# A change to a kernel

A Trainium2 kernel in raw Bass. Each change is traced through the code before it is run; then its result is given, and at the end why.

## The inputs

From the reference program:

~~~python
D_MODEL = 1024
BATCH = 1
SEQ = 256
DEPTH = 1
DEC_BATCH = 1
DEC_SEQ = 1024
PAST_LEN = 256
GRID_W = 64
D_ATT = 512
N_HEADS_ATT = 8
HEAD_DIM = 64
WIN_H = 8
WIN_W = 16
BAND_W = 2 * WIN_W
ATT_QBLOCK = 128
ATT_SCALE = HEAD_DIM ** -0.5
NEG_INF = -1e30
D_RG = 512
N_RG_BLOCKS = 8
RG_BLOCK = D_RG // N_RG_BLOCKS
CONV_W = 4
CONV_PAD_L = 2
CONV_PAD_R = 1
RG_C = 8.0
D_IN = 3 * D_ATT + 2 * D_RG
D_MIX = D_ATT + D_RG
N_KEYS = 128
N_EXPERTS = N_KEYS * N_KEYS
PEER_HEADS = 8
PEER_D_KEY = 256
PEER_D_HALF = PEER_D_KEY // 2
PEER_TOPK = 16
PEER_CHUNK = 128
RMS_EPS = 1e-6
kernel_name = "hybrid_natten_rglru_peer_diffusion_step"
_drawn_inputs = setup_inputs
def setup_inputs(seed: int = 0) -> dict:
    key = jax.random.key(seed)
    ks = jax.random.split(key, 26)
    nrm = lambda k, shape, s: jax.random.normal(k, shape, jnp.float32) * s
    lam_u = jax.random.uniform(ks[18], (DEPTH, 2, D_RG), jnp.float32, minval=0.9, maxval=0.999)
    return {
        "x_prompt": nrm(ks[0], (BATCH, SEQ, D_MODEL), 1.0),
        "x_sample": nrm(ks[1], (DEC_BATCH, DEC_SEQ, D_MODEL), 1.0),
        "c": nrm(ks[2], (DEC_BATCH, D_MODEL), 1.0),
        "cache_k": nrm(ks[3], (DEC_BATCH, DEPTH, PAST_LEN, N_HEADS_ATT, HEAD_DIM), 1.0),
        "cache_v": nrm(ks[4], (DEC_BATCH, DEPTH, PAST_LEN, N_HEADS_ATT, HEAD_DIM), 1.0),
        "state_rglru": nrm(ks[5], (DEC_BATCH, DEPTH, 2, D_RG), 0.5),
        "c_ctx": nrm(ks[6], (D_MODEL,), 1.0),
        "w_mod": nrm(ks[7], (DEPTH, D_MODEL, 6 * D_MODEL), 0.5 * D_MODEL ** -0.5),
        "b_mod": nrm(ks[8], (DEPTH, 6 * D_MODEL), 0.02),
        "norm_mix_w": 1.0 + nrm(ks[9], (DEPTH, D_MODEL), 0.02),
        "w_in": nrm(ks[10], (DEPTH, D_MODEL, D_IN), D_MODEL ** -0.5),
        "rpb": nrm(ks[11], (DEPTH, N_HEADS_ATT, 2 * WIN_H - 1, 2 * WIN_W - 1), 0.1),
        "conv_w": nrm(ks[12], (DEPTH, CONV_W, D_RG), CONV_W ** -0.5),
        "conv_b": nrm(ks[13], (DEPTH, D_RG), 0.02),
        "rg_w_a": nrm(ks[14], (DEPTH, 2, N_RG_BLOCKS, RG_BLOCK, RG_BLOCK), RG_BLOCK ** -0.5),
        "rg_b_a": nrm(ks[15], (DEPTH, 2, D_RG), 0.02),
        "rg_w_i": nrm(ks[16], (DEPTH, 2, N_RG_BLOCKS, RG_BLOCK, RG_BLOCK), RG_BLOCK ** -0.5),
        "rg_b_i": nrm(ks[17], (DEPTH, 2, D_RG), 0.02),
        "rg_lambda": jnp.log(lam_u) - jnp.log1p(-lam_u),
        "w_out": nrm(ks[19], (DEPTH, D_MIX, D_MODEL), D_MIX ** -0.5),
        "norm_ffn_w": 1.0 + nrm(ks[20], (DEPTH, D_MODEL), 0.02),
        "peer_w_q": nrm(ks[21], (DEPTH, D_MODEL, PEER_HEADS * PEER_D_KEY), D_MODEL ** -0.5),
        "peer_sub_keys": nrm(ks[22], (DEPTH, 2, N_KEYS, PEER_D_HALF), PEER_D_HALF ** -0.5),
        "peer_u": nrm(ks[23], (DEPTH, N_EXPERTS, D_MODEL), D_MODEL ** -0.5),
        "peer_v": nrm(ks[24], (DEPTH, N_EXPERTS, D_MODEL), 0.5),
        "norm_f_w": 1.0 + nrm(ks[25], (D_MODEL,), 0.02),
    }
def setup_inputs(seed=0):
    import zlib
    import numpy as np
    out = dict(_drawn_inputs(seed))
    spreads = {}
    factors = {'cache_k': 3.426,
     'cache_v': 2.861,
     'state_rglru': 6.07,
     'norm_mix_w': 2.859,
     'rpb': 8.0,
     'rg_b_a': 8.0,
     'rg_b_i': 6.837,
     'norm_ffn_w': 4.646,
     'norm_f_w': 2.803}
    for name, (base, spread) in spreads.items():
        noise = np.random.default_rng([zlib.crc32(name.encode()), seed]).standard_normal(out[name].shape)
        drawn = base * np.exp(spread * noise) if base else spread * noise
        out[name] = __import__('jax').numpy.asarray(drawn.astype(out[name].dtype))
    for name, factor in factors.items():
        out[name] = (out[name] * factor).astype(out[name].dtype)
    return out
~~~

## The kernel

This version passes the check below. Parts that the changes do not touch are left out, as marked.

~~~python
import itertools
from contextlib import ExitStack
from dataclasses import dataclass
import numpy as np
import concourse.bass as bass
from concourse import mybir
FP32 = mybir.dt.float32
FP32R = mybir.dt.float32r
BF16 = mybir.dt.bfloat16
U32 = mybir.dt.uint32
I32 = mybir.dt.int32
ALU = mybir.AluOpType
# ... lines 13 to 15 left out
D = 1024
# ... lines 17 to 24 left out
PLACE_DOTS = 24
# ... lines 26 to 34 left out
N_KEYS = 128
PEER_HEADS = 8
TOPK = 16
SLOTS = PEER_HEADS * TOPK
# ... lines 39 to 57 left out
class Chain:
    def __init__(self, engine, semaphore):
        self.engine, self.semaphore, self.n = engine, semaphore, 0
# ... lines 61 to 63 left out
    def wait(self):
        self.engine.wait_ge(self.semaphore, self.n)
# ... lines 66 to 68 left out
    def reset(self):
        self.engine.sem_clear(self.semaphore)
# ... lines 71 to 82 left out
    def sem(self, name):
        semaphore = self.stack.enter_context(self.nc.semaphore(f"{self.stage}_{name}"))
        self.semaphores.append(semaphore)
        return semaphore
    def block(self, clear=False):
# ... lines 88 to 93 left out
def modulation_and_input_norm(nc, io, keep, hT, early):
# ... lines 95 to 97 left out
    with Scope(nc, "mod") as s:
# ... lines 99 to 200 left out
        def _(pe):
            pe.wait_ge(ident_ready, 1)
            for t in range(TILES):
                pe.wait_ge(scaled_dve, t // 2 + 1) if t % 2 else pe.wait_ge(scaled_act, t // 2 + 1)
                for half, copied in enumerate((copied_act, copied_dve)):
# ... lines 206 to 271 left out
    at = slice(g.at, g.at + g.tokens)
# ... lines 273 to 277 left out
        last = nc.tensor.matmul(row_ps[g * MOD_ROWS:(g + 1) * MOD_ROWS, :], keep["silu"][:, k, :], slab(k),
                                start=(k < 4), stop=(k >= 4), tile_position=(0, g * MOD_ROWS))
# ... lines 280 to 284 left out
class Table:
    def __init__(self, tables, n, dtype):
        self.split = CONTEXT_GATHER * SLOTS
        latent = (GATHER_TILES - CONTEXT_GATHER) * SLOTS
        at = 4 * self.split + PLACE_DOTS + n * latent
        self.context = tables[:, n * self.split:(n + 1) * self.split].bitcast(dtype)
        self.latent = tables[:, at:at + latent].bitcast(dtype)
    def cut(self, lo, hi):
        return self.context[:, lo:hi] if hi <= self.split else self.latent[:, lo - self.split:hi - self.split]
    def latent_from(self, lo, count):
        return self.latent[:, lo:lo + count] if isinstance(lo, int) else self.latent[:, bass.ds(lo, count)]
KEY_RING = 4
# ... lines 297 to 303 stand in the diff
        self.row_in = [signals.sem(f"ahead_in{n}") for n in range(KEY_RING + MORE_ROWS)]
        self.dots = signals.sem("ahead_dots")
        self.keep = keep
        self.loads = [0] * (KEY_RING + MORE_ROWS)
        self.slot, self.turn, self.freed_by, self.last_use = {}, {}, {}, {}
    def rows(self, units, more=(), until=0):
# ... lines 310 to 313 left out
        for at, n in enumerate(units):
# ... lines 315 to 326 left out
class Edge:
    def __init__(self, scope, signals):
        self.u_raw = scope.sb("u_raw", [P, 2, KD, P])
        id_and_dot = scope.sb("id_and_dot", [P, 2, 2, KEYS_PER_ROUND], I32)
        self.u_id = id_and_dot[:, 0, :, :]
        self.dot = id_and_dot[:, 1, :, :].bitcast(FP32)
        self.act_row = scope.sb("act_row", [P, SLOTS])
# ... lines 334 to 338 left out
        self.g_first = signals.sem("edge_g_first")
        self.g_half = signals.sem("edge_g_half")
        self.g_rest = signals.sem("edge_g_rest")
def gather_keys(nc, io, ahead, pool, n):
    row, landed = ahead.slot[n]
    if n in ahead.freed_by:
        pool.wait_ge(ahead.dots, ahead.freed_by[n])
# ... lines 346 to 348 left out
def key_dot(nc, ahead, dve, n):
    row, landed = ahead.slot[n]
    dve.wait_ge(landed, ahead.turn[n])
    nc.vector.tensor_tensor_reduce(out=row, in0=row, in1=ahead.x[:, n // SLOTS - ahead.first, :], scale=1.0, scalar=0.0,
                                   op0=ALU.mult, op1=ALU.add, accum_out=ahead.keep["dot"][:, n:n + 1])\
      .then_inc(ahead.dots, 1)
# ... lines 355 to 374 left out
def factor_weigh(nc, keep, val, queries, dve):
    dve.wait_ge(queries.gelu_ready, 1)
    share = keep["share"].cut(0, CONTEXT_GATHER * SLOTS)
    nc.vector.tensor_tensor(share, keep["dot"][:, 0:CONTEXT_GATHER * SLOTS], share, ALU.mult)\
      .then_inc(val.factor_ready, CONTEXT_GATHER)
def factor_turn(nc, keep, val, pe, k, ps):
    pe.wait_ge(val.factor_ready, k + 1)
    nc.tensor.transpose(ps[:, 0:P], keep["share"].cut(k * SLOTS, (k + 1) * SLOTS), keep["ident"][:, :])\
# ... lines 383 to 389 left out
def gather_values(nc, io, keep, val, pool, k, q):
# ... lines 391 to 393 left out
    for t in range(4):
        at, slot = k * P + 4 * q + t, m % VALUE_GROUPS
        nc.gpsimd.indirect_dma_start(
            out=val.rows[slot][:, t, :], out_offset=None, in_=io["v_rows"].rearrange("a b n -> (a b) n"),
# ... lines 398 to 455 left out
def projection_and_rg_lru(nc, io, keep, g, hT, fused, v, early, ahead=None, units=(), spare=None, front=None):
    w_mod = io["w_mod"].rearrange("(j p) n -> p j n", p=P)
    context = g is CTX
    NT, TILES_G, CH = g.tokens, g.tiles, g.chunks
    C = len(CH)
# ... lines 461 to 469 left out
    RING = 2 * C
    with Scope(nc, f"proj_{g.name}") as s:
# ... lines 472 to 577 left out
        def _(pe):
# ... lines 579 to 625 left out
            for slot in range(SLOTS_PER_SLAB):
                gate_products(*tile_at(SLOTS_PER_SLAB * SLABS + slot))
                for u in v_units(slot):
# ... lines 629 to 633 left out
                    else:
                        pe.wait_ge(v_taken, u - RING + 1)
# ... lines 636 to 649 left out
        def _(act):
# ... lines 651 to 667 left out
            def copy_v(_, slot):
                for u in v_units(slot):
                    t, half = u % TILES_G, u // TILES_G
                    act.wait_ge(v_made, u + 1)
                    if WIDE_DOTS and u == 2 * FRONT_TILES:
                        act.wait_ge(ahead.dots, WIDE_DOTS)
# ... lines 674 to 736 left out
        def _(dve):
# ... lines 738 to 760 left out
            def dots(count):
# ... lines 762 to 788 left out
            def tile(ct, is_last):
# ... lines 790 to 812 left out
                if context:
                    edge = (NT - 1, 0)
# ... lines 815 to 839 left out
def attention(nc, io, keep, g, fused, v, catT, early, ahead=None, units=(), carried=()):
# ... lines 841 to 854 left out
    with Scope(nc, f"att_{g.name}") as s:
# ... lines 856 to 873 left out
        v_in = s.sem("v_in")
# ... lines 875 to 892 left out
        if not context:
            @block.sync
            def _(sp):
                sp.dma_start(v_ctx[:, :, :], io["v_ctx"].rearrange("l p n -> p l n")).then_inc(v_in, 16)
# ... lines 897 to 917 left out
        def _(pe):
# ... lines 919 to 943 left out
            def weigh(i):
# ... lines 945 to 950 left out
                for c, (at, w) in enumerate(chunks):
                    for half in range(2):
                        cut = slice((2 * j + half) * HD, (2 * j + half + 1) * HD)
                        if at < width:
                            values = v[0:w, at // P + key0 // P, cut]
                        else:
                            values = v[:, at // P, cut] if context else v_ctx[:, (at - width) // P, cut]
# ... lines 958 to 975 left out
            for i in range(len(STEPS)):
# ... lines 977 to 982 left out
                if i == 1 and not context:
                    pe.wait_ge(v_in, 16)
# ... lines 985 to 989 left out
        def _(act):
# ... lines 991 to 997 left out
            def move(i, half):
                n, j = STEPS[i]
                h, width = 2 * i + half, QUERIES[n][3]
                keys = parts(width)
# ... lines 1002 to 1026 left out
        def _(dve):
# ... lines 1028 to 1031 left out
            def dots(i):
# ... lines 1033 to 1094 left out
def out_projection(nc, io, keep, g, catT, scratch, ahead=None, units=(), queries=None):
# ... lines 1096 to 1098 left out
    with Scope(nc, f"out_{g.name}") as s:
# ... lines 1100 to 1207 left out
        def _(act):
# ... lines 1209 to 1229 left out
            if queries:
                made = keep["dot"][:, 0:CONTEXT_GATHER * SLOTS]
                act.wait_ge(ahead.dots, CONTEXT_GATHER * SLOTS)
                nc.scalar.activation(made, made, ACT.Gelu).then_inc(queries.gelu_ready, 1)
        @block.vector
        def _(dve):
            nc.vector.memset(eps[:, :], EPS).then_inc(eps_ready, 1)
            dots_left = list(units)
            def dots(count):
# ... lines 1239 to 1305 left out
def query_product(nc, q_ps, slab, ct, h2T, at, width, halfway=None):
    for k in range(KD):
        last = nc.tensor.matmul(q_ps[:, 0:width], slab[:, k, ct * P:(ct + 1) * P], h2T[:, k, at:at + width],
                                start=(k == 0), stop=(k == KD - 1))
# ... lines 1310 to 1312 left out
def routing(nc, io, keep, g, h2T, scratch, routes, ahead=None, val=None, early=None, queries=None, front=None):
# ... lines 1314 to 1316 left out
    C = len(CH)
# ... lines 1318 to 1329 left out
    with Scope(nc, f"route_{g.name}") as s:
# ... lines 1331 to 1405 left out
        def _(pe):
            values_left = list(val.units) if val else []
            def values(count):
# ... lines 1409 to 1411 left out
            for a in range(SLABS):
# ... lines 1413 to 1416 left out
                for c, at, width, tiles, turn0 in chunks(a):
# ... lines 1418 to 1420 left out
                    for ct in range(4 if not made_before else 0):
# ... lines 1422 to 1427 left out
                        query_product(nc, q_ps[ct], slab[:, a % 2, :, :], ct, h2T, g.at + at, width,
                                      lambda: values(taken // 2)).then_inc(q_made, 1)
# ... lines 1430 to 1528 left out
        def _(pool):
            values_left = list(val.units) if val else []
            def values(count):
# ... lines 1532 to 1691 left out
def place_weights(nc, io, keep, scratch, routes, ahead, edge):
    first, second, weight = routes
    UNITS = PEER_HEADS // 2 * LATENT_TILES
    BATCH, BATCHES = 4, 4
# ... lines 1696 to 1700 left out
    with Scope(nc, "place") as s:
# ... lines 1702 to 1760 left out
        def _(pool):
            def gather_late(rows):
                for i in rows:
# ... lines 1764 to 1768 left out
                    nc.gpsimd.indirect_dma_start(
                        out=late_row[i % LATE_RING], out_offset=None, in_=io["v_rows"].rearrange("a b n -> (a b) n"),
                        in_offset=bass.IndirectOffsetOnAxis(ap=keep["value_id"].cut(at, at + 1), axis=0))\
                      .then_inc(edge.late_in[i % LATE_RING], 16)
# ... lines 1773 to 1777 left out
            def body(t, m, before):
                for n in KEYS[KEY_RING + PLACE_DOTS * before // TOTAL:KEY_RING + PLACE_DOTS * (before + 1) // TOTAL]:
                    gather_keys(nc, io, ahead, pool, n)
                if before % 2:
                    gather_late(range(LATE_RING + 2 * before - 2, LATE_RING + 2 * before + 2))
            walk(body)
        @block.vector
        def _(dve):
# ... lines 1786 to 1802 left out
            def body(t, m, before):
                for b in range(BATCHES):
                    at = m * STEP + b * BATCH
                    if before:
                        dve.wait_ge(made, BATCHES * (before - 1) + b + 1)
                    if made_by_act(before, b):
                        nc.vector.tensor_tensor(
                            hot[:, b, 1, :, :], keep["iota"][:, :].unsqueeze(1).broadcast_to([P, BATCH, N_KEYS]),
                            cols[:, t, 1, at:at + BATCH].unsqueeze(2).broadcast_to([P, BATCH, N_KEYS]), ALU.is_equal)\
                          .then_inc(hot_ready, 1)
                    elif b in SCALED_BY_ACT:
                        nc.vector.tensor_tensor(
                            hot[:, b, :, :, :],
                            keep["iota"][:, :].unsqueeze(1).unsqueeze(1).broadcast_to([P, 2, BATCH, N_KEYS]),
                            cols[:, t, 0:2, at:at + BATCH].unsqueeze(3).broadcast_to([P, 2, BATCH, N_KEYS]),
                            ALU.is_equal).then_inc(hot_ready, 1)
                    else:
                        nc.vector.tensor_tensor(
                            hot[:, b, 1, :, :], keep["iota"][:, :].unsqueeze(1).broadcast_to([P, BATCH, N_KEYS]),
                            cols[:, t, 1, at:at + BATCH].unsqueeze(2).broadcast_to([P, BATCH, N_KEYS]), ALU.is_equal)
                        for k in range(BATCH):
                            last = nc.vector.tensor_scalar(
                                hot[:, b, 0, k, :], keep["iota"][:, :], cols[:, t, 0, at + k:at + k + 1],
                                cols[:, t, 2, at + k:at + k + 1], ALU.is_equal, ALU.mult)
                        last.then_inc(dve_ready, 1)
                if before == 0:
                    dve.wait_ge(edge.x_in[0], 16)
                for n in KEYS[PLACE_DOTS * before // TOTAL:PLACE_DOTS * (before + 1) // TOTAL]:
                    key_dot(nc, ahead, dve, n)
            walk(body)
        @block.tensor
        def _(pe):
# ... lines 1835 to 1839 left out
            nc.tensor.transpose(v_ps[:, 0:P], keep["share"].cut((CONTEXT_GATHER - 1) * SLOTS, CONTEXT_GATHER * SLOTS),
                                keep["ident"][:, :]).then_inc(factor_turned, 1)
            def late_products(g):
                pe.wait_ge(column_ready, g + 1)
                for i in range(4 * g, 4 * g + 4):
                    pe.wait_ge(edge.late_in[i % LATE_RING], 16 * (i // LATE_RING) + 16)
# ... lines 1846 to 1852 left out
            def body(t, m, before):
                for b in range(BATCHES):
                    if b == 2 and before % 2 and before < LATE_STEPS:
                        late_products(before // 2)
                    if b in SCALED_BY_ACT:
                        pe.wait_ge(scaled, 2 * before + SCALED_BY_ACT.index(b) + 1)
                        if made_by_act(before, b):
                            pe.wait_ge(hot_ready, 2 * before + SCALED_BY_ACT.index(b) + 1)
                    else:
                        pe.wait_ge(dve_ready, 2 * before + SCALED_BY_DVE.index(b) + 1)
                    if before:
                        pe.wait_ge(placed, BATCHES * (before - 1) + b + 1)
                    for k in range(BATCH):
                        last = nc.tensor.matmul(ps[b][:, k * N_KEYS:(k + 1) * N_KEYS], hot[:, b, 0, k, :],
                                                hot[:, b, 1, k, :], start=True, stop=True)
                    last.then_inc(made, 1)
            walk(body)
        @block.scalar
        def _(act):
# ... lines 1872 to 1886 left out
            def late_values(before):
                if before % 2 == 0 and before // 2 + 1 < LATE_GROUPS:
                    factor_column(before // 2 + 1)
                if before == LATE_STEPS:
                    act.wait_ge(values_done, LATE_GROUPS)
                    nc.scalar.dma_start(keep["acc"][:, :, :].rearrange("p t n -> p (t n)").rearrange("p (k n) -> p k n", k=KD),
                                        scratch["h2T"]).then_inc(edge.h2_in, 16)
# ... lines 1894 to 1898 left out
                if before == LATE_STEPS + 2:
                    act.wait_ge(late_stored, 64)
                    for n in range(2):
                        nc.scalar.dma_start(edge.u_raw[:, n, :, :], io["uT"][n]).then_inc(edge.u_in[n], 16)
            def scale_batch(t, m, before, b):
                at = m * STEP + b * BATCH
                act.wait_ge(hot_ready, 2 * before + SCALED_BY_ACT.index(b) + 1)
                for k in range(BATCH):
# ... lines 1907 to 1909 left out
            def make_batch(t, m, before, b):
                act.wait_ge(made, BATCHES * (before - 1) + b + 1)
                for k in range(BATCH):
                    own = m // 2 * BATCH + k
# ... lines 1914 to 1917 left out
                for k in range(BATCH):
                    own, at = m // 2 * BATCH + k, m * STEP + b * BATCH + k
# ... lines 1920 to 1922 left out
            def copy_batches(step, batches):
                t, m = step // STEPS, step % STEPS
                for b in batches:
                    act.wait_ge(made, BATCHES * step + b + 1)
                    nc.scalar.activation(tokens_in_grid(t, m * STEP + b * BATCH),
                                         ps[b][:, :].rearrange("p (t r e) -> p r e t", t=BATCH, e=2), ACT.Copy)\
                      .then_inc(placed, 1)
            def body(t, m, before):
                scale_batch(t, m, before, 0)
                if before:
                    copy_batches(before - 1, (2, 3))
                late_values(before)
                make_batch(t, m, before, 2) if made_by_act(before, 2) else scale_batch(t, m, before, 2)
                if m == 0 and t >= 2:
                    act.wait_ge(stored[t % 2], 16 * (t // 2))
                copy_batches(before, (0, 1))
            walk(body)
            copy_batches(TOTAL - 1, (2, 3))
            act.wait_ge(placed, DENSE_TILES * PER_TILE)
            nc.scalar.dma_start(half_target(1, FIRST_PAIRS, N_KEYS // 2), half_grid(1, FIRST_PAIRS, N_KEYS // 2))\
              .then_inc(edge.g_rest, 16)
        @block.sync
        def _(sp):
            sp.dma_start(ahead.x[:, 0, :], scratch["h2"][0]).then_inc(edge.x_in[0], 16)
# ... lines 1947 to 1950 left out
            sp.dma_start(half_target(0, 0, N_KEYS // 2), half_grid(0, 0, N_KEYS // 2)).then_inc(edge.g_half, 16)
            sp.wait_ge(placed, DENSE_TILES * PER_TILE)
            sp.dma_start(half_target(1, 0, FIRST_PAIRS), half_grid(1, 0, FIRST_PAIRS)).then_inc(edge.g_first, 16)
            sp.wait_ge(stored[0], 32)
            sp.wait_ge(stored[1], 16)
def experts(nc, io, keep, scratch, ahead, edge):
    ROUNDS, PAIR = N_KEYS // 2, 2
    TOK = DENSE_TILES * P
    LATENT_GATHER = GATHER_TILES - CONTEXT_GATHER
# ... lines 1960 to 1966 stand in the diff
    FINAL_ORDER = STORED_TILES + [SUMMED_TILE] + list(range(DENSE_TILES))
    with Scope(nc, "exp") as s:
        with Scope(nc, "exp_final") as last_rows:
            final_row = last_rows.sb("row", [P, 12, D])
# ... lines 1971 to 1976 left out
        with Scope(nc, "exp_whole") as first:
            v_whole = [first.sb(f"v{parity}", [P, PAIR, D]) for parity in range(2)]
            w_whole = [first.sb(f"w{parity}", [P, PAIR, TOK]) for parity in range(2)]
        v = [[s.sb(f"v_hi{parity}", [P, PAIR, D], FP32R)] for parity in range(2)]
        w = [[s.sb(f"w_hi{parity}", [P, PAIR, TOK], FP32R)] for parity in range(2)]
# ... lines 1982 to 1984 left out
        u_first, u_id, dot, act_row = edge.u_raw, edge.u_id, edge.dot, edge.act_row
        key_row, xs = ahead.row, (ahead.x[:, 0, :], keep["second_x"])
# ... lines 1987 to 1997 left out
        stored_rows = {t: spare_rows[2 * n:2 * n + 2] for n, t in enumerate(STORED_TILES)}
        factor = s.sb("factor", [P, SLOTS])
        factorT = s.sb("factorT", [P, P])
        hot = s.sb("hot", [P, 2, 4, QUAD])
        value_row = s.sb("value_row", [P, VALUE_RING, D])
        more_row = s.sb("more_row", [P, 2, D])
        with Scope(nc, "exp_v") as raw:
            v_raw = [raw.sb(f"raw{parity}", [P, PAIR, D]) for parity in range(2)]
        for parity in range(2):
            v[parity].append(s.sb(f"v_lo{parity}", [P, PAIR, D], FP32R))
        for parity in range(2):
            w[parity].append(s.sb(f"w_lo{parity}", [P, PAIR, TOK], FP32R))
        a_ps = [s.psum(f"a_ps{n}", [P, SLAB]) for n in range(2)]
        o_ps = [s.psum(f"o_ps{n}", [P, 2, SLAB]) for n in range(2)]
        v_ps = s.psum("v_ps", [P, D])
        x_hi_ready = s.sem("x_hi_ready")
        xT_ready = s.sem("xT_ready")
# ... lines 2015 to 2022 stand in the diff
        v_hi_ready = s.sem("v_hi_ready")
        v_ready = s.sem("v_ready")
        a_made = s.sem("a_made")
        hidden_ready = s.sem("hidden_ready")
# ... lines 2027 to 2031 left out
        x_in = edge.x_in
        key_slots = [key_row[:, n, :] for n in range(RING)] + freed_rows + [more_row[:, n, :] for n in range(2)]
        key_in = [s.sem(f"key_in{n}") for n in range(BATCH)]
        wide_in = [s.sem(f"wide_in{n}") for n in range(WIDE)]
        value_in = [s.sem(f"value_in{n}") for n in range(2)]
        dots = s.sem("dots")
# ... lines 2038 to 2051 left out
        x2_ready = s.sem("x2_ready")
        squared = s.sem("squared")
        root_ready = s.sem("root_ready")
        rstd_ready = s.sem("rstd_ready")
        y_ready = s.sem("y_ready")
# ... lines 2057 to 2062 stand in the diff
            if t < DENSE_TILES:
                return acc[:, t, :]
            return out[:, :] if t == SUMMED_TILE else stored_rows[t][0]
        def mixed_row(t):
            if t < DENSE_TILES:
                return key_row[:, t, :]
            return keep["second_x"] if t == SUMMED_TILE else stored_rows[t][1]
        def has_key(n):
            return not isinstance(n, int) or n < N_KEYS
# ... lines 2072 to 2078 stand in the diff
                body(FIRST + TURN * k, 0, "both", k + 1, 0)
                body(FIRST + TURN * k + 1, 1, "both", None, 1)
                with engine.Fori(1, TURN // 2) as i:
                    body(FIRST + TURN * k + 2 * i, 0, "both", None, 2 * i)
                    body(FIRST + TURN * k + 2 * i + 1, 1, "both", None, 2 * i + 1)
            body(LAST, 0, "last", LATENT_GATHER, 0)
            body(LAST + 1, 1, "last", None, 1)
            with engine.Fori(1, FIRST // 2 - 1) as i:
                body(LAST + 2 * i, 0, "last", None, 2 * i)
                body(LAST + 2 * i + 1, 1, "last", None, 2 * i + 1)
            body(ROUNDS - 2, 0, "last", None, FIRST - 2)
            body(ROUNDS - 1, 1, "last", None, FIRST - 1)
            body(ROUNDS, 0, "end", LATENT_GATHER + 1, None)
        def at_least(r, n):
# ... lines 2093 to 2111 stand in the diff
            return u_first[:, e, :, :] if isinstance(n, int) and n < PAIR else u_in_lo[:, e, :, :]
        def value_groups(r, mode):
            if mode in ("both", "last"):
                return [2 * r - 2 * FIRST + i for i in range(2)]
            return []
        def value_turns(r, mode):
            if mode in ("both", "last"):
                return [r - FIRST, r - FIRST]
            return []
        @block.sync
        def _(sp):
# ... lines 2123 to 2127 left out
            def body(r, parity, mode, tile, _):
                if mode == "end":
                    load_rows()
                    return
                if tile == 0:
                    sp.dma_start(xs[1], scratch["h2"][1]).then_inc(x_in[1], 16)
                def load_g():
                    if at_least(r, 1):
                        sp.wait_ge(weighted, 2 * r)
                    else:
                        sp.wait_ge(edge.g_half, 16)
                        sp.wait_ge(edge.g_first, 16)
                    sp.dma_start(g_raw[:, :, :, :], scratch["g"][r].rearrange("a t h e n -> a (t h) e n")).then_inc(g_in, 16)
                if mode == "keys":
                    if at_least(r, 1):
                        load_g()
                    load_u(2 * r + 2, 0)
                    load_u(2 * r + 3, 1)
                    if not at_least(r, 1):
# ... lines 2147 to 2160 stand in the diff
                    sp.wait_ge(edge.g_rest, 16)
                if tile is not None and tile >= 2:
                    store(tile - 2)
                if mode == "both" and tile is not None and tile + 1 < LATENT_GATHER:
                    sp.wait_ge(dots, SLOTS * tile + RING)
                    sp.dma_start(xs[(tile + 1) % 2], scratch["h2"][tile + 1]).then_inc(x_in[(tile + 1) % 2], 16)
# ... lines 2167 to 2169 left out
            def load_rows():
# ... lines 2171 to 2173 left out
                for t in STORED_TILES:
                    if t == STORED_TILES[-1]:
                        sp.wait_ge(dots, SLOTS * LATENT_GATHER + HALF_SLOTS + RING)
# ... lines 2177 to 2185 left out
            walk(sp, body)
            for n, t in enumerate(FINAL_ORDER):
# ... lines 2188 to 2191 left out
        def _(pe):
            pe.sem_inc(a_made, 2)
            pe.sem_inc(values_done, 2)
            def body(r, parity, mode, tile, _):
                groups = list(zip(range(4), value_groups(r, mode), value_turns(r, mode)))
                first = tile is not None
                def values(count):
                    for _ in range(min(count, len(groups))):
                        i, m, turn = groups.pop(0)
                        pe.wait_ge(hot_ready, m + 1)
                        pe.wait_ge(value_in[i % 2], 64 * turn + 64)
                        for t in range(4):
                            for half in range(2):
                                mm = nc.tensor.matmul(
                                    v_ps[QUAD * t:QUAD * (t + 1), half * SLAB:(half + 1) * SLAB],
                                    hot[:, i % 2, t, :], value_row[:, 4 * (i % 2) + t, half * SLAB:(half + 1) * SLAB],
# ... lines 2208 to 2210 left out
                if mode != "end":
                    for e in range(PAIR):
# ... lines 2213 to 2215 left out
                        for k in range(KD):
                            if isinstance(r, int) and n == 0:
# ... lines 2218 to 2223 left out
                        if e == 0 and groups and tile is not None:
# ... lines 2225 to 2230 left out
                                                           factor[:, 0:HALF_SLOTS], keep["ident"][:, :], start=True, stop=True)
                            turn.then_inc(factor_turned, 1)
                if at_least(r, 1):
                    g = r - 1
# ... lines 2235 to 2242 stand in the diff
                    for t in range(DENSE_TILES):
                        pe.wait_ge(added, DENSE_TILES * (g + 1) + t - 1)
                        for e in range(PAIR):
                            for part, xp in () if whole else ((0, 0), (0, 1), (1, 0)):
                                for c in range(2):
                                    mm = nc.tensor.matmul(
                                        o_ps[t % 2][:, c, :], w[1 - parity][part][:, e, t * P:(t + 1) * P],
                                        v[1 - parity][xp][:, e, c * SLAB:(c + 1) * SLAB],
                                        start=(e == 0 and part == 0 and xp == 0), stop=(e == 1 and part == 1))
                            for c in range(2) if whole else ():
                                mm = nc.tensor.matmul(
                                    o_ps[t % 2][:, c, :], w_whole[1 - parity][:, e, t * P:(t + 1) * P],
                                    v_whole[1 - parity][:, e, c * SLAB:(c + 1) * SLAB], start=(e == 0), stop=(e == 1))
                        mm.then_inc(o_made, 1)
                        if t % 2:
                            values(1)
            walk(pe, body)
        @block.scalar
        def _(act):
# ... lines 2262 to 2264 left out
            act.sem_inc(v_hi_ready, PAIR * FIRST)
            act.sem_inc(w_hi_ready, PAIR * FIRST)
# ... lines 2267 to 2273 left out
            act.wait_ge(edge.h2_in, 16)
            for k in range(KD):
                nc.scalar.activation(xT[0][:, k, :], h2T[:, k, :], ACT.Copy).then_inc(x_hi_ready, 1)
            split_u(1, 1, 0)
            nc.scalar.activation(act_row[:, 0:PLACE_DOTS],
                                 keep["dot"][:, CONTEXT_GATHER * SLOTS:CONTEXT_GATHER * SLOTS + PLACE_DOTS], ACT.Gelu)
            def body(r, parity, mode, tile, local):
# ... lines 2281 to 2287 stand in the diff
                    if e == 0 and tile is not None and tile >= 2:
                        take_out(tile - 2)
                    act.wait_ge(a_made, n + 1 + 2)
                    if mode == "keys":
                        if at_least(r, 1):
                            act.wait_ge(weighted, n - 1)
                    else:
                        if isinstance(r, int) and r == FIRST:
                            act.wait_ge(weighted, n - 1)
                        act.wait_ge(w_ready, n - 1 + 2)
                    nc.scalar.activation(hidden[:, e, :], a_ps[e][:, :], ACT.Gelu).then_inc(hidden_ready, 1)
                    if mode != "keys":
                        act.wait_ge(weighted, n + 1)
                        nc.scalar.activation(w[parity][0][:, e, :], hidden[:, e, :], ACT.Copy).then_inc(w_hi_ready, 1)
                        if e == 0:
                            v_hi(0)
                split_u(2 * r + 2, 0, r + 1)
                if mode != "keys":
                    v_hi(1)
# ... lines 2307 to 2313 stand in the diff
                    nc.scalar.activation(target, dot[:, parity, 0:len(keys)], ACT.Gelu).then_inc(gelu_ready, 1)
            def take_out(k):
                act.wait_ge(values_done, GROUPS * k + GROUPS + 2)
                act.wait_ge(out_stored, 16 * k + 16)
                nc.scalar.activation(out[:, :], v_ps[:, :], ACT.Copy).then_inc(out_ready, 1)
            walk(act, body)
            act.wait_ge(eps_ready, 1)
            for n, t in enumerate(FINAL_ORDER):
# ... lines 2322 to 2327 left out
        def _(pool):
            def body(r, parity, mode, tile, _):
                if mode == "end":
                    return
                c = Chain(pool, own_pool)
                keys, groups = key_units(r, mode), value_groups(r, mode)
                if keys:
                    at = keys[0] - (SLOTS - HALF_SLOTS) if mode == "last" else keys[0]
                    c.step(nc.gpsimd.tensor_copy(u_id[:, parity, 0:len(keys)],
                                                 keep["expert_id"].latent_from(at, len(keys))))
                if groups:
                    c.step(nc.gpsimd.tensor_copy(
                        v_id[:, parity, 0:4 * len(groups)],
                        keep["value_id"].latent_from(4 * groups[0], 4 * len(groups))))
# ... lines 2342 to 2354 stand in the diff
                            in_=io["u_rows"] if mode != "last" else io["v_rows"].rearrange("a b n -> (a b) n"),
                            in_offset=bass.IndirectOffsetOnAxis(ap=u_id[:, parity, j:j + 1], axis=0))\
                          .then_inc(landed, 16)
                    else:
                        if t == 0:
                            pool.wait_ge(values_done, n + 1)
                            if at_switch:
                                pool.wait_ge(dots, SLOTS - WIDE + 4 * j + 8 + RING)
                            pool.sem_inc(passed, 1)
                        nc.gpsimd.indirect_dma_start(
                            out=value_row[:, 4 * (j % 2) + t, :], out_offset=None,
                            in_=io["v_rows"].rearrange("a b n -> (a b) n"),
                            in_offset=bass.IndirectOffsetOnAxis(ap=v_id[:, parity, 4 * j + t:4 * j + t + 1], axis=0))\
                          .then_inc(value_in[j % 2], 16)
                c.reset()
            walk(pool, body)
        @block.vector
        def _(dve):
            dve.sem_inc(w_ready, 2 + PAIR * FIRST)
            dve.sem_inc(v_ready, PAIR * FIRST)
            dve.sem_inc(added, DENSE_TILES)
            dve.sem_inc(dots, RING + PLACE_DOTS)
# ... lines 2377 to 2388 left out
            def body(r, parity, mode, tile, local):
# ... lines 2390 to 2392 left out
                keys = list(zip(range(WIDE), key_units(r, mode), key_turns(r, mode)))
                groups = list(zip(range(4), value_groups(r, mode)))
                new_tile = tile is not None and (not isinstance(tile, int) or tile) and mode != "end"
                last = mode == "end"
                wide = mode == "keys"
                def dot_product():
                    if not keys:
                        return
                    j, n, turn = keys.pop(0)
# ... lines 2402 to 2404 left out
                    if j == 0 and at_least(r, 2):
# ... lines 2406 to 2410 left out
                    nc.vector.tensor_tensor_reduce(out=row, in0=row, in1=x, scale=1.0, scalar=0.0, op0=ALU.mult, op1=ALU.add,
                                                   accum_out=dot[:, parity, j:j + 1]).then_inc(dots, 1)
                def late_value(j, n, turn):
                    row, landed = key_slot(r, j, mode)
                    dve.wait_ge(landed, 16 * turn + 16)
                    at = HALF_SLOTS + BATCH * local + j
                    own_factor = factor[:, at:at + 1] if isinstance(at, int) else factor[:, bass.ds(at, 1)]
                    if j == 0 and tile is not None:
                        dve.wait_ge(factor_ready, tile)
                        nc.vector.tensor_scalar(late_sum, row, own_factor, None, ALU.mult).then_inc(dots, 1)
                    else:
                        dve.wait_ge(dots, n + RING)
                        nc.vector.scalar_tensor_tensor(late_sum, row, own_factor, late_sum, ALU.mult, ALU.add)\
                          .then_inc(dots, 1)
                def factors():
                    if new_tile:
                        k = tile - 1
                        dve.wait_ge(gelu_ready, r)
                        nc.vector.tensor_tensor(factor[:, :], act_row[:, :], keep["share"].latent_from(k * SLOTS, SLOTS),
# ... lines 2430 to 2439 left out
                def spread():
                    if not groups:
                        return
                    i, m = groups.pop(0)
                    q = 2 * local + i
# ... lines 2445 to 2448 left out
                    column = columns[:, q:q + 1] if isinstance(q, int) else columns[:, bass.ds(q, 1)]
                    four = factorT[:, 4 * q:4 * q + 4] if isinstance(q, int) else factorT[:, bass.ds(4 * q, 4)]
# ... lines 2451 to 2453 left out
                def weigh(e):
                    if not last:
# ... lines 2456 to 2458 left out
                        target = w_whole[parity][:, e, :] if wide else hidden[:, e, :]
# ... lines 2460 to 2462 left out
                def split_w(e):
                    if not last:
                        dve.wait_ge(w_hi_ready, 2 * r + e + 1)
                        nc.vector.tensor_tensor(w[parity][1][:, e, :], hidden[:, e, :], f32(w[parity][0][:, e, :]),
                                                ALU.subtract).then_inc(w_ready, 1)
                def split_v(e, back=1):
                    if back == 0 or not (isinstance(r, int) and r == FIRST):
                        side = parity if back == 0 else 1 - parity
                        split(v[side][1][:, e, :], v_raw[side][:, e, :], v[side][0][:, e, :],
                              v_hi_ready, v_ready, 2 * r - 2 * back + e)
                def next_u(e):
                    if not last and has_key(2 * r + 2 + e):
                        split_u(2 * r + 2 + e, e)
                def add_tile(back, t):
                    if at_least(r, back):
                        g = r - back
                        dve.wait_ge(o_made, DENSE_TILES * g + t + 1)
                        dve.wait_ge(added, DENSE_TILES * g + t + 1)
                        nc.vector.tensor_tensor(acc[:, t, :], o_ps[t % 2][:, :, :].rearrange("p c n -> p (c n)"),
                                                acc[:, t, :], ALU.add).then_inc(added, 1)
                if isinstance(r, int) and r == 1:
# ... lines 2484 to 2488 left out
                if mode == "last" and new_tile:
                    dve.wait_ge(pairs_ready, 2)
                DOT = dot_product
                if wide:
                    add_tile(2, DENSE_TILES - 1)
                    DOT(); DOT(); DOT(); DOT()
                    weigh(0)
                    if isinstance(r, int) and r == 0:
# ... lines 2497 to 2503 stand in the diff
                factors(); DOT()
                add_tile(2, DENSE_TILES - 1)
                if not new_tile:
                    spread()
                DOT(); split_v(0)
                if not new_tile:
                    spread()
                DOT(); weigh(0)
# ... lines 2512 to 2514 left out
                DOT(); split_w(0); spread()
                split_v(1)
                DOT(); weigh(1); DOT(); split_w(1); spread()
                DOT(); add_tile(1, 0); next_u(0); DOT(); add_tile(1, 1); next_u(1)
                if isinstance(r, int) and r == ROUNDS - 1:
                    split_v(0, 0); split_v(1, 0)
            def end(r):
# ... lines 2522 to 2528 left out
                def summed():
                    k = LATENT_GATHER - 1
                    dve.wait_ge(values_done, GROUPS * k + PAIR_GROUPS + 2)
                    dve.wait_ge(dots, SLOTS * LATENT_GATHER + HALF_SLOTS + RING)
# ... lines 2533 to 2562 left out
            walk(dve, lambda r, parity, mode, tile, local: end(r) if mode == "end" else body(r, parity, mode, tile, local))
ROOM = {"x1": (TILES, P, D), "h2T": (P, KD, DENSE_TILES * P), "g": (N_KEYS // 2, P, DENSE_TILES, 2, 2, P // 2),
        "h2": (GATHER_TILES - CONTEXT_GATHER, P, D), "gate": (P, 2, D), "ffn": (TILES, P, D)}
def program(nc, io):
    scratch = {name: nc.dram_tensor(f"scratch_{name}", shape, FP32).ap() for name, shape in ROOM.items()}
    with Scope(nc, "keep") as s:
# ... lines 2569 to 2578 left out
        tables = s.sb("tables", [P, 4 * CONTEXT_GATHER * SLOTS + PLACE_DOTS + 3 * (GATHER_TILES - CONTEXT_GATHER) * SLOTS])
        keep["expert_id"], keep["value_id"], keep["share"] = [Table(tables, n, t) for n, t in enumerate((I32, I32, FP32))]
        keep["dot"] = tables[:, 3 * CONTEXT_GATHER * SLOTS:4 * CONTEXT_GATHER * SLOTS + PLACE_DOTS]
# ... lines 2582 to 2585 left out
        with Scope(nc, "mix") as m:
            featT = m.sb("featT", [P, KD, T])
            with Scope(nc, "ahead") as a:
# ... lines 2589 to 2599 left out
                with Scope(nc, "heads_early") as e:
# ... lines 2601 to 2605 left out
                    with Scope(nc, "heads") as h:
                        fused = h.sb("fused", [P, K0 + 4, LAT.tokens])
                        units = range(CONTEXT_GATHER * SLOTS)
# ... lines 2609 to 2619 left out
        with Scope(nc, "edge") as e:
            edge = Edge(e, s)
            ahead.hold(e, CONTEXT_GATHER, 1)
            place_weights(nc, io, keep, scratch, routes, ahead, edge)
            experts(nc, io, keep, scratch, ahead, edge)
# ... lines 2625 to 2629 left out
    arrays, io = laid_out(inputs), {}
    for name, a in arrays.items():
        io[name] = nc.dram_tensor(f"in_{name}", a.shape, mybir.dt.from_np(a.dtype), kind="ExternalInput").ap()
    for name, shape in OUTPUTS.items():
        io[name] = nc.dram_tensor(f"out_{name}", shape, FP32, kind="ExternalOutput").ap()
# ... lines 2635 to 2641 left out
def laid_out(inputs):
# ... lines 2643 to 2648 left out
    for n, w in enumerate((a["rg_w_a"][0, 0], a["rg_w_i"][0, 0], a["rg_w_a"][0, 1], a["rg_w_i"][0, 1])):
# ... lines 2650 to 2679 left out
~~~

## The check

Each version is built for the chip and then run in the instruction-level simulator with its race detector on. The run must end, and the outputs must be finite and agree with the reference within bounds. A version can fail by a data race, a semaphore race, a deadlock, NaN or inf, wrong values, a read of memory that it has not written, or a refusal by the build. The simulator fills memory that was never written with NaN and refuses most reads of bytes that still belong to an earlier tile.

## Change 1, to the kernel above

~~~diff
--- before.py
+++ after.py
@@ -297,7 +297,7 @@
 MORE_ROWS = 4
 VALUE_RING = 8
 FIRST_PAIRS = 2
-KEYS_PER_ROUND = (SLOTS - PLACE_DOTS) // 8
+KEYS_PER_ROUND = 14
 LATE_RING = 6
 class Ahead:
     def __init__(self, keep, signals):
@@ -1960,7 +1960,8 @@
     BATCH, RING = 8, KEY_RING
     GROUPS = P // 4
     FIRST, TURN = 8, SLOTS // BATCH
-    WIDE = (SLOTS - PLACE_DOTS) // FIRST
+    FEW = 10
+    WIDE = (SLOTS - PLACE_DOTS - 2 * FEW) // (FIRST - 2)
     LAST = FIRST + (LATENT_GATHER - 1) * TURN
     STORED_TILES = [t for t in range(DENSE_TILES, TILES) if t != DENSE_TILES + LATENT_GATHER - 1]
     SUMMED_TILE = DENSE_TILES + LATENT_GATHER - 1
@@ -2015,8 +2016,8 @@
         zeroed = s.sem("zeroed")
         pairs_ready = s.sem("pairs_ready")
         u_in = edge.u_in
-        v_in = [s.sem(f"v_in{n}") for n in range(2)]
-        whole_in = [[s.sem(f"whole_in{parity}{e}") for e in range(PAIR)] for parity in range(2)]
+        v_in = s.sem("v_in")
+        whole_in = [s.sem(f"whole_in{parity}") for parity in range(2)]
         g_in = s.sem("g_in")
         u_hi_ready = s.sem("u_hi_ready")
         u_ready = s.sem("u_ready")
@@ -2057,6 +2058,7 @@
         y_out = s.sem("y_out")
         own_pool = s.sem("own_pool")
         block = s.block()
+        v_pairs = io["v_rows"].rearrange("p (r e) n -> p r e n", e=PAIR)
         def f32(a):
             return a.bitcast(FP32)
         def ffn_row(t):
@@ -2072,7 +2074,9 @@
         def walk(engine, body):
             body(0, 0, "keys", 0, None)
             body(1, 1, "keys", None, FIRST + 1)
-            with engine.Fori(1, FIRST // 2) as i:
+            body(2, 0, "keys", None, FIRST + 2)
+            body(3, 1, "keys", None, FIRST + 3)
+            with engine.Fori(2, FIRST // 2) as i:
                 body(2 * i, 0, "keys", None, 2 * i + FIRST)
                 body(2 * i + 1, 1, "keys", None, 2 * i + 1 + FIRST)
             for k in range(LATENT_GATHER - 1):
@@ -2093,19 +2097,21 @@
             return not isinstance(r, int) or r >= n
         def key_units(r, mode):
             if mode == "keys":
-                return [PLACE_DOTS + WIDE * r + j for j in range(WIDE)]
+                if not at_least(r, 2):
+                    return [PLACE_DOTS + FEW * r + j for j in range(FEW)]
+                return [WIDE * r - 2 * WIDE + PLACE_DOTS + 2 * FEW + j for j in range(WIDE)]
             if mode in ("both", "last"):
                 return [BATCH * r + (SLOTS - BATCH * FIRST) + j for j in range(BATCH)]
             return []
         def key_turns(r, mode):
             if mode == "keys":
-                return [r for j in range(WIDE)]
+                return [r if j < FEW else r - 2 for j in range(WIDE if at_least(r, 2) else FEW)]
             if mode in ("both", "last"):
                 return [r - FIRST for j in range(BATCH)]
             return []
         def key_slot(r, j, mode):
             if mode == "keys":
-                slots = [key_row[:, n, :] for n in range(RING)] + [value_row[:, n, :] for n in range(VALUE_RING)] + [out[:, :]]
+                slots = [key_row[:, n, :] for n in range(RING)] + [value_row[:, n, :] for n in range(VALUE_RING)] + [out[:, :], more_row[:, 1, :]]
                 return slots[j], wide_in[j]
             return key_slots[j], key_in[j]
         def raw_u(n, e):
@@ -2147,14 +2153,11 @@
                         load_g()
                     if at_least(r, 2):
                         sp.wait_ge(o_made, DENSE_TILES * (r - 1))
-                    for e in range(PAIR):
-                        n = 2 * r + e
-                        sp.dma_start(v_whole[parity][:, e, :], io["v_rows"][:, n, :]).then_inc(whole_in[parity][e], 16)
+                    sp.dma_start(v_whole[parity][:, :, :], v_pairs[:, r, :, :]).then_inc(whole_in[parity], 16)
                 else:
                     load_g()
                     sp.wait_ge(o_made, DENSE_TILES * (r - 1))
-                    for e in range(PAIR):
-                        sp.dma_start(v_raw[parity][:, e, :], io["v_rows"][:, 2 * r + e, :]).then_inc(v_in[e], 16)
+                    sp.dma_start(v_raw[parity][:, :, :], v_pairs[:, r, :, :]).then_inc(v_in, 16)
                     for e in range(PAIR):
                         load_u(2 * r + 2 + e, e)
                 if isinstance(r, int) and r == 1:
@@ -2235,8 +2238,7 @@
                     whole = mode == "keys" or isinstance(r, int) and r == FIRST
                     if whole:
                         pe.wait_ge(weighted, 2 * g + 2)
-                        for e in range(PAIR):
-                            pe.wait_ge(whole_in[1 - parity][e], 8 * g + (8 if parity == 0 else 16))
+                        pe.wait_ge(whole_in[1 - parity], 8 * g + (8 if parity == 0 else 16))
                     else:
                         pe.wait_ge(w_ready, 2 * g + 2 + 2)
                         pe.wait_ge(v_ready, 2 * g + 2)
@@ -2281,7 +2283,8 @@
                 if mode == "end":
                     return
                 def v_hi(e):
-                    act.wait_ge(v_in[e], 16 * r + 16 - 16 * FIRST)
+                    if e == 0:
+                        act.wait_ge(v_in, 16 * r + 16 - 16 * FIRST)
                     nc.scalar.activation(v[parity][0][:, e, :], v_raw[parity][:, e, :], ACT.Copy).then_inc(v_hi_ready, 1)
                 for e in range(PAIR):
                     n = 2 * r + e
@@ -2307,7 +2310,7 @@
                 split_u(2 * r + 3, 1, r + 1)
                 keys = key_units(r, mode) if mode != "last" else []
                 if keys:
-                    at = PLACE_DOTS + WIDE * r if mode == "keys" else BATCH * local
+                    at = keys[0] if mode == "keys" else BATCH * local
                     target = act_row[:, at:at + len(keys)] if isinstance(at, int) else act_row[:, bass.ds(at, len(keys))]
                     act.wait_ge(dots, keys[-1] + 1 + RING)
                     act.sem_inc(passed, 1)
@@ -2342,13 +2345,17 @@
                 c.wait()
                 at_switch = mode == "both" and isinstance(r, int) and r == FIRST
                 moves = [("key", j, n, 0) for j, n in enumerate(keys)]
-                moves += [("value", i, m, t) for i, m in enumerate(groups) for t in range(4)]
+                values = [("value", i, m, t) for i, m in enumerate(groups) for t in range(4)]
+                moves = moves[0:4] + values[0:4] + moves[4:8] + values[4:8] if at_switch else moves + values
                 for what, j, n, t in moves:
                     if what == "key":
                         row, landed = key_slot(r, j, mode)
                         if mode == "keys" and not at_least(r, 1) and j == RING:
                             pool.wait_ge(edge.g_half, 16)
-                        pool.wait_ge(dots, n + 1 + RING - len(keys) if mode != "keys" or at_least(r, 1) else n + 1)
+                        if isinstance(r, int) and r == 2 and j == WIDE - 1:
+                            pool.wait_ge(edge.g_rest, 16)
+                        since = FEW if isinstance(r, int) and r in (1, 2) else len(keys)
+                        pool.wait_ge(dots, n + 1 + RING - since if mode != "keys" or at_least(r, 1) else n + 1)
                         pool.sem_inc(passed, 1)
                         nc.gpsimd.indirect_dma_start(
                             out=row, out_offset=None,
@@ -2497,7 +2504,7 @@
                         dve.wait_ge(xT_ready, KD)
                         nc.vector.memset(acc[:, :, :], 0.0).then_inc(zeroed, 1)
                     DOT(); DOT(); DOT(); weigh(1); DOT()
-                    add_tile(1, 0); DOT(); next_u(0); DOT(); add_tile(1, 1); DOT(); next_u(1); DOT(); add_tile(1, 2); DOT()
+                    add_tile(1, 0); DOT(); next_u(0); DOT(); add_tile(1, 1); DOT(); next_u(1); DOT(); add_tile(1, 2); DOT(); DOT()
                     return
                 if not (isinstance(r, int) and r == FIRST):
                     add_tile(2, DENSE_TILES - 2)
~~~

### Trace

1. The diff in order.
 - `KEYS_PER_ROUND` becomes 14 (it was 104 // 8 = 13), which sets the width of `u_id` and `dot`.
 - `FEW = 10` is new, and `WIDE` = (128 - 24 - 20) // 6 = 14.
 - `v_in` becomes one semaphore, and `whole_in` becomes one per parity.
 - `v_pairs` is a view of `v_rows`.
 - `walk` peels rounds 2 and 3; the loop becomes `Fori(2, 4)`.
 - `key_units`, `key_turns` and `key_slot` change; `more_row[:, 1, :]` becomes slot 13.
 - SP issues one v DMA per round. PE and ACT waits follow. The Gelu target uses `keys[0]`.
 - Pool reorders its moves at the switch, waits on `g_rest`, and uses `since`.
 - DVE gains one `DOT()`.

2. Key numbering. Round 0 gives 24..33 and round 1 gives 34..43. Round 2 starts at 28 - 28 + 24 + 20 = 44 and gives 44..57. Round 4, the first in the loop, gives 72..85. Round 7 gives 114..127. Round 8 gives 64 + 64 = 128 onwards, so the numbers are contiguous. `act_row` is written up to 114 + 14 = 128 = SLOTS. The last id column is 13, inside a width of 14. The slot list has 4 + 8 + 1 + 1 = 14 rows, and `wide_in` has 14 semaphores.

3. Does DVE consume every key? The wide branch has 4 DOTs, then 3, then 1, then 6, which is 14. In rounds 0 and 1 the surplus calls return at `if not keys`. The `dots` semaphore starts at `RING + PLACE_DOTS` = 28, so key n finished means n + 5. ACT waits `keys[-1] + 1 + RING`: 38 in round 0, 48 in round 1, 62 in round 2. Each is the exact value after that round's last key.

4. Landed counts. Slots below 10 are filled in every round, so turn r is right. Slots 10..13 are first filled in round 2, so r - 2 gives 0 there and 5 in round 7, six fills in all. The dot product's own wait is left out. The matching line in `late_value` waits `16 * turn + 16`, and the turn values fit that form.

5. Are rows overwritten before their dot is done?
 - Round 1: `since` = 10, so key 34 waits for 29, which is key 24 done, the same slot.
 - Round 2: key 44 waits for 39, which is key 34 done. Keys 54..57 wait for keys 44..47 of the same round, issued earlier, and their slots have had no earlier key.
 - Round 3: `since` = 14, so key 58 waits for 49, key 44, and key 71 waits for 62, key 57.
 - Round 7: key 127 waits for 118, key 113, slot 13 of round 6.
 - Round 0 waits `n + 1`: key 33 needs 34, key 29 done, which landed earlier. No cycle arises.

6. Is `u_id` overwritten while earlier gathers read it? The round 2 copy follows round 1's last wait, 43 + 5 - 10 = 38, so key 33 is done and with it all of round 0. The round 3 copy follows 57 + 5 - 10 = 52, key 47, past round 1's last key 43. The round 4 copy follows key 57. Round 9's copy follows round 8's key 135, which waited for 132, key 127. All are covered.

7. The new row `more_row[:, 1, :]`. It is written first by the gather of key 57, so no unwritten read occurs. Could its bytes still be read by the stores issued at the end of `place`? Those stores signal `g_half`, `g_first` and `g_rest`. Pool waited on `g_half` in round 0 at j == RING. It now waits on `g_rest` at `j == WIDE - 1` in round 2, which is an integer because the round is peeled. `g_first` was waited on by SP before the round 0 `g` load. DVE's weighing uses that load, though its wait line is left out; 52 dots come after `weigh(0)` of round 0 in DVE's order. Later, `key_slots[7]` is the same row: key 135 waits for 132, exactly key 127. `out` takes key 126 last, and `take_out` runs only for tile >= 2.

8. The switch order is keys 128..131, values of group 0, keys 132..135, values of group 1. Group 0 writes `value_row` 0..3, which were slots 4..7 with keys 118..121. Its wait is 128 - 14 + 8 + 4 = 126, which is key 121 done. Group 1 writes rows 4..7, keys 122..125, and waits for 130, key 125 done. Group 0 no longer follows the wait of key 135, but its own wait suffices. `values_done` starts at 2 against waits of 1 and 2, so nothing there blocks. The key waits are 125..128 and 129..132; all of them are met by round 7's dots.

9. `whole_in`. Round g adds 16 to its parity. For g = 0 PE waits 16, g = 2 gives 32, g = 1 gives 16, g = 7 gives 64. Could two DMAs share the count in flight? The Trainium skill's DMA page warns that a later transfer's early increments can fill an earlier wait. SP issues round r only after `o_made` reaches 4(r - 1), so PE has consumed round r - 2 of that parity. That closes the question.

10. `v_in` now serves both parities, one 16 per round. ACT waits 16 in round 8 and 32 in round 9. Could round 9's transfer fill round 8's wait? SP's `load_g` first waits `weighted` >= 18, which needs hidden e = 1 of round 8. ACT produces that after `v_hi(0)`, and so after the `v_in` wait. `v_hi(1)` needs no second wait: the one DMA covers both halves and ACT passed the wait earlier in program order. Overwriting `v_raw` waits for `o_made` of round r - 2, whose products wait on `v_ready`, after both the copies and the splits.

11. DMA shapes. `v_pairs[:, r, :, :]` is [128, 2, 1024], matching `v_whole[parity]` and `v_raw[parity]`, and pair element e is row 2r + e. The partitions are dim 0.

12. Peeled rounds 2 and 3 carry `local` = FIRST + 2 and FIRST + 3, matching the loop's formula. `raw_u` picks the early tile only for n < 2, and `at_least(2, 2)` is true. The id tile grows from 208 to 224 bytes per partition, and the semaphore count falls by two net.

13. Nothing printed fails. The riskiest new access is the gather of key 57 into `more_row[:, 1, :]`, closed by `pool.wait_ge(edge.g_rest, 16)` together with the earlier `g_half` wait and the dot count. The remaining doubt lies in the left-out lines. The forecast is a pass.

Verdict before the run: it passes the check (chance of passing: 88 in 100).

### Result

The version passed the check. It also gave the right result on a Trainium2 chip.

## Why change 1 passed

A near version failed with a data race:

~~~text
RaceCondition: Single-core race (core 0)
WRITE(exp_more_row) without proper synchronization with prior op READ(place_grid1) that updates keep_edge_g_rest to 16, but this WRITE only waited on keep_edge_g_rest >= 0 since its last clear or decrement (16 increments before that are not counted). Both are SDMA packets (numbered per (queue, engine) ring, over the whole run, in the order their producers registered them): prior is packets on HWDGE queue of Activation (qActDynamicHW) engines 0,1,2,3,4,5,6,7,8,9,10,11,12,13,14,15 (#7 on engine 0); current is packets on SWDGE queue 0 (qPoolDynamic) engines 0,1,2,3,4,5,6,7,8,9,10,11,12,13,14,15 ( [cut]
[cut]
~~~

From that version to this one:

~~~diff
--- before.py
+++ after.py
@@ -2112,5 +2112,5 @@
         def key_slot(r, j, mode):
             if mode == "keys":
-                slots = key_slots[0:RING] + [more_row[:, 0, :]] + [value_row[:, n, :] for n in range(VALUE_RING)] + [out[:, :]]
+                slots = [key_row[:, n, :] for n in range(RING)] + [value_row[:, n, :] for n in range(VALUE_RING)] + [out[:, :], more_row[:, 1, :]]
                 return slots[j], wide_in[j]
             return key_slots[j], key_in[j]
@@ -2352,6 +2352,7 @@
                         row, landed = key_slot(r, j, mode)
                         if mode == "keys" and not at_least(r, 1) and j == RING:
-                            pool.wait_ge(edge.g_first, 16)
                             pool.wait_ge(edge.g_half, 16)
+                        if isinstance(r, int) and r == 2 and j == WIDE - 1:
+                            pool.wait_ge(edge.g_rest, 16)
                         since = FEW if isinstance(r, int) and r in (1, 2) else len(keys)
                         pool.wait_ge(dots, n + 1 + RING - since if mode != "keys" or at_least(r, 1) else n + 1)
@@ -2366,5 +2367,5 @@
                             pool.wait_ge(values_done, n + 1)
                             if at_switch:
-                                pool.wait_ge(dots, SLOTS - WIDE + 4 * j + 9 + RING)
+                                pool.wait_ge(dots, SLOTS - WIDE + 4 * j + 8 + RING)
                             pool.sem_inc(passed, 1)
                         nc.gpsimd.indirect_dma_start(
~~~

The easiest place to break is the new fourteenth row, `more_row[:, 1, :]`. The near version's message names `exp_more_row` written by a Pool gather with no wait on the Activation queue's DMA that reads `place_grid1`, the store that signals `keep_edge_g_rest`. So the row's buffer reuses bytes of the placement grid.

The near version put `more_row[:, 0, :]` right after the `RING` rows, so round 0's fifth gather (key 28) wrote it. Of the placement stores' semaphores Pool had waited there only on `g_first` and `g_half`; the message counts the wait on `g_rest` as >= 0.

The passing version takes the row last, first written by key 57 in round 2, behind `pool.wait_ge(edge.g_rest, 16)`. No other printed wait on Pool's path stands in for it: SP waits `g_rest` only in round 1, after that round's `g` load, and key 57's `dots` wait of 52 shows only that key 47 is done, which precedes round 2's `weigh(0)`.

The same version drops Pool's own `g_first` wait. SP waits `g_first` before round 0's `g` load, and key 47's dot follows the weighing of rounds 0 and 1 in DVE's order; the wait that ties DVE to the load is left out.

The rule comes from the message and from the skill's DMA page: only a waited completion semaphore orders a DMA on another queue after an HWDGE DMA.

The trace in hindsight. The forecast was right. Step 7 decided it: it asked whether the placement stores still read the new row and closed it with the `g_rest` wait. One false count there: "52 dots come after `weigh(0)` of round 0". 52 is the value of `dots`, which starts at 28, so 24 dots are done (keys 24..47), and round 0's first four precede its `weigh(0)`. The conclusion stands, since key 47 comes later. The other numbers recount correctly: keys 44..57 in round 2, 126 and 130 at the switch, `whole_in` 16, 32 and 64, net two fewer semaphores. The pass settles the doubts on `g_first`, the shared `v_in` and the reordered switch for this build. Steps 4 and 7 rested on left-out DVE waits.

To carry over. When a gather gains a destination row that reuses bytes of an earlier stage's buffer, find every DMA that still reads those bytes, and check that the issuing engine waits for each one's completion semaphore, or is ordered behind a wait on it, before the first write.
